# A change to a kernel

A Trainium2 kernel in raw Bass. Each change is traced through the code before it is run; then its result is given, and at the end why.

## The inputs

From the reference program:

~~~python
D_MODEL = 1024
BATCH = 1
SEQ = 256
DEPTH = 2
GRID_W = 64
CTX_LEN = 256
D_SSM = 512
SSM_GROUP = 16
N_SSM_GROUPS = D_SSM // SSM_GROUP
SSM_STATE = 64
D_CONV = 512
CONV_WIDTH = 31
CONV_PAD = CONV_WIDTH // 2
D_MIX = D_SSM + D_CONV
D_IN = D_SSM + 2 * D_CONV
D_FF = 2816
N_EXPERTS = 8
TOP_K = 2
D_FF_EXPERT = 2816
N_MOD = 6
EPS = 1e-6
DT_MIN = 1e-3
DT_MAX = 1e-1
kernel_name = "hybrid_s5_conformer_moe_dit"
~~~

The reference program's inputs, by name, type and shape:

~~~text
x: float32 [1, 256, 1024]
c: float32 [1, 1024]
ctx: float32 [1, 256, 1024]
c_ctx: float32 [1024]
w_ada: float32 [2, 1024, 6144]
b_ada: float32 [2, 6144]
g_pre_mix: float32 [2, 1024]
g_post_mix: float32 [2, 1024]
g_pre_ffn: float32 [2, 1024]
g_post_ffn: float32 [2, 1024]
w_in: float32 [2, 1024, 1536]
ssm_lam_re: float32 [2, 2, 32, 64]
ssm_lam_im: float32 [2, 2, 32, 64]
ssm_log_dt: float32 [2, 2, 32]
ssm_b_re: float32 [2, 2, 32, 64, 16]
ssm_b_im: float32 [2, 2, 32, 64, 16]
ssm_c_re: float32 [2, 2, 32, 16, 64]
ssm_c_im: float32 [2, 2, 32, 16, 64]
ssm_d: float32 [2, 512]
ssm_w_glu: float32 [2, 512, 512]
ssm_b_glu: float32 [2, 512]
conv_w: float32 [2, 31, 512]
conv_b: float32 [2, 512]
conv_ln_g: float32 [2, 512]
conv_ln_b: float32 [2, 512]
w_out: float32 [2, 1024, 1024]
ffn_w_gate: float32 [1, 1024, 2816]
ffn_w_up: float32 [1, 1024, 2816]
ffn_w_down: float32 [1, 2816, 1024]
moe_w_router: float32 [1, 1024, 8]
moe_b_router: float32 [1, 8]
moe_w_gate: float32 [1, 8, 1024, 2816]
moe_w_up: float32 [1, 8, 1024, 2816]
moe_w_down: float32 [1, 8, 2816, 1024]
~~~

## The kernel

This version passes the check below. Parts that the changes do not touch are left out, as marked.

~~~python
from contextlib import ExitStack
import concourse.bass as bass
from concourse import mybir
ALU = mybir.AluOpType
ACT = mybir.ActivationFunctionType
AX_X = mybir.AxisListType.X
F32 = mybir.dt.float32
I32 = mybir.dt.int32
U32 = mybir.dt.uint32
P = 128
HP = 64
TWO_PI = 6.283185307179586
# ... lines 13 to 18 left out
def hybrid_backbone(nc, x, c, ctx_in, c_ctx, w_ada, b_ada, g_pre_mix, g_post_mix, g_pre_ffn, g_post_ffn, w_in,
# ... lines 20 to 22 left out
    _, S, D = x.shape
    T = 2 * S
    L = w_ada.shape[0]
    KC = D // P
    DS = ssm_d.shape[1]
    MC = DS // P
    G, NS, GH = b_re.shape[2:]
# ... lines 30 to 34 left out
    CW = conv_w.shape[1]
    PAD = CW // 2
    FF = ffn_gate.shape[2]
    FN = FF // P
# ... lines 39 to 42 left out
    LAT = slice(S, T)
    ALL = slice(0, T)
    assert (S, D, L, DS, G, NS, GH, FN) == (256, 1024, 2, 512, 32, 64, 16, 22) and FE == FF
    with ExitStack() as stack:
        sems = {}
        def sem(name):
            if name not in sems:
                sems[name] = stack.enter_context(nc.semaphore(name))
            return sems[name]
# ... lines 52 to 54 left out
        aT = sb("aT", [P, KC, T])
# ... lines 56 to 60 left out
        ps = stack.enter_context(nc.psum_tensor("ps", [P, 8, 512], F32))
        def view(start, dims, names):
            size = 1
            for d in dims:
                size *= d
            return work[:, start:start + size].rearrange(f"p ({names}) -> p {names}", **dict(zip(names.split(), dims)))
# ... lines 67 to 75 left out
        T1 = view(14848, [G, 4, GH], "g i h")
        U = view(16896, [G, NJ], "g j")
        GO = view(16896, [MC, T], "m t")
# ... lines 79 to 92 left out
        hid = view(4608, [FN, T], "f t")
# ... lines 94 to 115 left out
        ones = sb("ones", [P, P])
        before = sb("before", [P, P])
        eyeh = sb("eyeh", [P, GH])
        eps_t = sb("eps_t", [P, 1])
        vT = sb("vT", [P, 112])
# ... lines 121 to 128 left out
        a1 = sb("a1", [P, 2, 64])
# ... lines 130 to 138 left out
        sq = sb("sq", [P, 2, T])
        std = sb("std", [P, T])
        rstd = sb("rstd", [P, T])
        sg = sb("sg", [P, 2, T])
# ... lines 143 to 191 left out
        def exchanged(l, m):
            return aT[:, MC + m, LAT if l else ALL].rearrange("p (i t) -> p i t", t=S)
        xin = aT[:, :, :].rearrange("p k t -> p (k t)").rearrange("p (i n) -> p i n", i=4)
        def slot(n):
# ... lines 196 to 201 stand in the diff
        def add_block(l, u, b):
            at["ada", l, u, b] = len(steps)
            steps.append([(0, 2, NU, w_ada[l, 2 * P * b:2 * P * b + 2 * P, NU * u:NU * u + NU]
                           .rearrange("(k p) n -> p k n", p=P))])
            used.append(("ada_done", BLOCKS * UNITS.index((l, u)) + b + 1))
# ... lines 207 to 212 left out
        for l in range(L):
            at["in", l] = len(steps)
            steps += [[cols(w_in[l], 512 * i, 512 * i + 512)] for i in range(3)]
            used += [(f"u_done{l}", 4), (f"vg_done{l}", MC), (f"vg_done{l}", MC)]
# ... lines 217 to 221 left out
            at["glu", l] = len(steps)
            steps += [[cols(w_glu[l], 0, DS)]]
            used += [(f"glu_done{l}", MC)]
            at["out", l] = len(steps)
            steps += [[cols(w_out[l], 512 * i, 512 * i + 512)] for i in range(2)]
# ... lines 227 to 236 stand in the diff
                add_unit(*UNITS[4])
        grouped = {at["glu", l]: w_glu[l] for l in range(L)}
        grouped.update({at["out", l] + i: w_out[l][:, 512 * i:512 * i + 512] for l in range(L) for i in range(2)})
        landed = []
        per_slot = [0, 0, 0]
        for n, s in enumerate(steps):
            per_slot[n % 3] += 16 * (len(s) if n not in grouped else MC + (grouped[n].shape[0] > DS))
            landed.append(per_slot[n % 3])
# ... lines 245 to 248 left out
        def weights(n, i=0):
            a, k, w, _ = steps[n][i]
            return slot(n)[:, a:a + k * w].rearrange("p (k w) -> p k w", k=k)
# ... lines 252 to 260 left out
        NC = len(CHUNK)
# ... lines 262 to 267 left out
        def width(i):
# ... lines 269 to 313 left out
        def _(sp):
            def load(n):
                if n >= 3:
                    name, count = used[n - 3]
                    sp.wait_ge(sem(name), count)
                if n in grouped:
                    src = by_group(grouped[n][0:DS], 0)
                    for k in range(MC):
                        sp.dma_start(weights(n)[:, k, :], src[k // 2, k % 2]).then_inc(sem(f"ring_in{n % 3}"), 16)
                    if grouped[n].shape[0] > DS:
                        sp.dma_start(weights(n)[:, MC:KC, :], grouped[n][DS:].rearrange("(k p) n -> p k n", p=P))\
                            .then_inc(sem(f"ring_in{n % 3}"), 16)
                    return
                for i, (_, _, _, src) in enumerate(steps[n]):
                    sp.dma_start(weights(n, i), src).then_inc(sem(f"ring_in{n % 3}"), 16)
# ... lines 329 to 335 left out
            sp.dma_start(rows_z[:, 2], lam_re.rearrange("l d (q a) p -> (l d q) (a p)", a=2)).then_inc(r, 16)
            sp.dma_start(rows_z[:, 3], lam_im.rearrange("l d (q a) p -> (l d q) (a p)", a=2)).then_inc(r, 16)
            sp.dma_start(load_dt, log_dt.rearrange("l d (q a) -> (l d q) a", a=2)).then_inc(r, 16)
            sp.dma_start(load_d, ssm_d.rearrange("l (g h) -> g l h", h=GH)).then_inc(r, 16)
            sp.dma_start(rows_v[96:96 + KC], c_ctx.rearrange("(c p) -> c p", p=P)).then_inc(r, 16)
            sp.dma_start(rows_v[96 + KC:96 + 2 * KC], c[0].rearrange("(c p) -> c p", p=P)).then_inc(r, 16)
            for i, src in enumerate((ctx_in, x)):
                sp.dma_start(xin[:, 2 * i:2 * i + 2, :], src[0].rearrange("(i p) n -> p i n", p=P)).then_inc(sem("x_in"), 16)
            def load_k(l, h, qq):
                n = 4 * l + 2 * h + qq
                R = R_of[qq]
                sp.wait_ge(sem("r_ready"), n + 1)
                if 2 * l + h:
                    sp.wait_ge(sem("y_chunks"), 2 * (2 * l + h))
# ... lines 350 to 356 left out
            k_after = {at["ada", 0, 1, 0]: [(0, 0, 0), (0, 0, 1)],
                       at["ada", 0, 2, 3]: [(0, 1, 0), (0, 1, 1)],
                       at["ada", 1, 2, 0]: [(1, 0, 0), (1, 0, 1)],
                       at["glu", 1]: [(1, 1, 0), (1, 1, 1)]}
            sp.wait_ge(sem("rows_in"), 16 * 13)
            sp.wait_ge(sem("more_rows_in"), 16 * 4)
            for n in range(len(steps)):
                load(n)
                if n == BLOCKS - 2:
                    sp.dma_start(early, w_ada[0, 2 * P * (BLOCKS - 1):2 * P * BLOCKS, 0:NU].rearrange("(k p) n -> p k n", p=P))\
                        .then_inc(sem("early_in"), 16)
                if n == at["in", 0]:
# ... lines 369 to 376 stand in the diff
                def load(n, i, src):
                    if n >= NBUF:
                        sp.wait_ge(sem("block_used"), n - NBUF + 1)
                    sp.dma_start(wblock(n)[:, :, 0:src.shape[2]], src.rearrange("e (k p) n -> p (e k) n", p=P))\
# ... lines 381 to 401 left out
            sp.wait_ge(sem("ftok_turned"), 4)
            sp.wait_ge(sem("ranked"), 1)
# ... lines 404 to 407 left out
            sp.wait_ge(sem("routed"), 1)
# ... lines 409 to 411 left out
            for i in range(2):
                sp.wait_ge(sem("rows_out"), i + 1)
                sp.dma_start(out[0, i * P:(i + 1) * P, :], hT[:, 4 * i:4 * i + 4, 0:S]).then_inc(sem("out_done"), 16)
            sp.wait_ge(sem("out_done"), 32)
        @block.gpsimd
        def _(pool):
# ... lines 418 to 424 left out
            pool.memset(ones[:], 1.0).then_inc(n, 1)
# ... lines 426 to 428 left out
            def load_c(l):
                for i, w in enumerate((c_re, c_im)):
# ... lines 431 to 437 left out
            pool.affine_select(out=before[:], in_=ones[:], compare_op=ALU.is_gt, fill=0.0, base=0,
                               pattern=[[1, P]], channel_multiplier=-1).then_inc(n, 1)
# ... lines 440 to 446 stand in the diff
                      allow_small_or_imprecise_dtypes=True).then_inc(sem("slots_counted"), 1)
            for k in range(KC):
# ... lines 449 to 451 left out
        def _(act):
# ... lines 453 to 468 left out
            act.activation(sc[:, :, 0:2].rearrange("p k s -> p s k"), vT[:, 96:112].rearrange("p (s k) -> p s k", s=2),
                           ACT.Silu).then_inc(sem("silu_c"), 1)
            for k in range(KC):
                act.wait_ge(sem("x_turned"), k + 1)
                act.activation(hT[:, k, :], ps[:, 3 + k % 4, :], ACT.Copy).then_inc(sem("x_copied"), 1)
# ... lines 474 to 477 left out
            def spread_in(l, h, qq, banks):
                n = quarter(l, h, qq)
                for i in range(4):
                    act.wait_ge(sem("w_turned"), 4 * n + i + 1)
                    act.activation(Wst[:, i // 2, i % 2, 4 * qq:4 * qq + 4, :],
                                   ps[:, banks[i], :].rearrange("p (q x) -> p q x", q=4), ACT.Copy).then_inc(sem("w_copied"), 1)
                for i in range(4):
                    d, r_ = i // 2, i % 2
                    b = Bb[:, r_, d, HQ * h + 4 * qq:HQ * h + 4 * qq + 4, :].rearrange("p q (s h) -> p q s h", s=1)
                    act.activation(table(h, qq, d)[:, r_].rearrange("p q (s h) -> p q s h", h=GH),
                                   b.broadcast_to([P, 4, CL, GH]), ACT.Copy).then_inc(sem("b_spread"), 1)
            def copy_u(l, i):
# ... lines 490 to 497 left out
                act.activation(dst[HP:P], src[:, 1], ACT.Copy).then_inc(sem(f"u_copied{l}"), 1)
# ... lines 499 to 505 left out
            def exchange(l, m):
                act.wait_ge(sem(f"gated{l}"), MC)
                for a in range(2):
                    to, fr = slice(HP * (1 - a), HP * (1 - a) + HP), slice(HP * a, HP * a + HP)
                    act.activation(exchanged(l, m)[to], apad[fr, m, l:2, PAD:PAD + S], ACT.Copy).then_inc(sem("exchanged"), 1)
            def sort_glu(l, k):
                n = at["glu", l]
                act.wait_ge(sem(f"ring_in{n % 3}"), landed[n])
# ... lines 514 to 526 left out
            def norm(n, src, ready):
                cs = norm_cols(n)
                for k in range(KC):
# ... lines 530 to 533 left out
                    act.activation(sq[:, i % 2, cs], src(k), ACT.Square, scale=D ** -0.5).then_inc(sem("sq_ready"), 1)
                root(n)
            def root(n):
                cs = norm_cols(n)
                act.wait_ge(sem("sq_used"), KC * n + KC)
                act.activation(std[:, cs], ps[:, 6, cs], ACT.Sqrt, bias=eps_t[:, 0:1]).then_inc(sem("std_ready"), 1)
            def shift(n):
                l, i = n // 4, 3 * (n % 4 // 2)
                for k in range(KC):
                    for j, (s, cols_) in enumerate(streams(norm_cols(n))):
                        act.wait_ge(sem(f"scaled{n}"), k * len(streams(norm_cols(n))) + j + 1)
                        act.activation(aT[:, k, cols_], aT[:, k, cols_], ACT.Identity,
                                       bias=modT[:, l, KC * i + k, s:s + 1]).then_inc(sem(f"a_ready{n}"), 1)
            def conv_out(l, m):
                act.wait_ge(sem("tap_used"), (l * MC + m + 1) * CW)
                n = T - S * l
                act.activation(aT[:, MC + m, S * l:T], ps[:, 7, 0:n], ACT.Identity,
                               bias=vT[:, 72 + MC * l + m:73 + MC * l + m])
                act.activation(apad[:, m, l:2, PAD:PAD + S], ps[:, 6, 0:n].rearrange("p (i t) -> p i t", t=S), ACT.Copy)\
                    .then_inc(sem(f"conv_copied{l}"), 1)
            root(0)
            for l in range(L):
                lat = LAT if l else ALL
                n0 = 4 * l
                if l:
                    norm(n0, lambda k: hT[:, k, norm_cols(n0)], lambda k: act.wait_ge(sem("h_ready3"), k + 1))
# ... lines 560 to 566 stand in the diff
                        o = X[:, i // 2, i % 2]
                        if i // 2:
                            o = o[:, ::-1]
                        act.activation(o, ps[:, i, :].rearrange("p (q i b) -> p i q b", i=NB, b=NB), ACT.Copy).then_inc(sem("x_states"), 1)
                def copy_r(h, qq, banks):
                    n = 4 * l + 2 * h + qq
                    for i in range(4):
                        act.wait_ge(sem("r_done"), 4 * n + 2 * (i // 2) + 2)
                        act.activation(R_of[qq][:, i // 2, i % 2], ps[:, banks[i], :].rearrange("p (q x) -> p q x", q=4),
                                       ACT.Copy).then_inc(sem("r_copied"), 1)
# ... lines 577 to 642 left out
                taps(l, 3, 8, CW - MC)
                last_taps(l)
                conv_out(l, 3)
# ... lines 646 to 677 stand in the diff
                act.activation(ftok[:, i // 2, 512 * (i % 2):512 * (i % 2) + 512], ps[:, i, :], ACT.Copy)\
                    .then_inc(sem("ftok_copied"), 1)
            act.wait_ge(sem("top2"), 1)
            act.activation(gw[:, :, 1:2], gw[:, :, 0:1], ACT.Exp).then_inc(sem("gate_exp"), 1)
            for i in range(4):
                act.wait_ge(sem("htok_turned"), i + 1)
                act.activation(htok[:, i // 2, 512 * (i % 2):512 * (i % 2) + 512], ps[:, i, :], ACT.Copy)\
                    .then_inc(sem("htok_copied"), 1)
            act.wait_ge(sem("gain_rows"), 1)
            act.activation(arow.rearrange("p (b n) -> p b n", b=2), ps[:, 6:8, :], ACT.Copy).then_inc(sem("arow_copied"), 1)
            def experts(ph):
# ... lines 689 to 694 left out
                for i in range(4):
                    act.wait_ge(sem("gates_turned"), 5 * ph + i + 1)
                    act.activation(Gt[:, 4 * (i // 2):4 * (i // 2) + 4, P * (i % 2):P * (i % 2) + P],
                                   ps[:, i, :].rearrange("p (r s) -> p r s", r=4), ACT.Copy).then_inc(sem("moved"), 1)
                act.wait_ge(sem("gates_turned"), 5 * ph + 5)
                act.activation(Gt[:, NE:NE + NW, :].rearrange("p r (t s) -> p t r s", t=2),
                               ps[:, 4, :].rearrange("p (t r s) -> p t r s", t=2, r=NW), ACT.Copy).then_inc(sem("moved"), 1)
                def copy_turned(i):
                    for j in range(parts(i)):
# ... lines 704 to 707 left out
                        act.activation(hTs[:, i % 2, t:t + nt, 0:rows],
                                       ps[:, 4, 0:P * nt].rearrange("p (t s) -> p t s", t=nt)[:, :, 0:rows],
                                       ACT.Copy).then_inc(sem("h_copied"), 1)
                def copy_y(p):
                    act.wait_ge(sem("block_used"), b0 + down_end[6 * p + 5])
                    if p0 + p:
                        act.wait_ge(sem("spread"), 4 * (p0 + p))
                    if p < NW:
                        last = act.activation(yH.rearrange("p (b n) -> p b n", b=2), ps[:, 5:7, :], ACT.Copy)
                    else:
                        act.activation(yH[:, 0:512], ps[:, 5, :], ACT.Copy)
                        for q in range(2):
                            last = act.activation(yB[TP * q:TP * q + TP, 256 * (q % 2):256 * (q % 2) + 256],
                                                  ps[TP * q:TP * q + TP, 6, 0:256], ACT.Copy)
                    last.then_inc(sem("y_ready"), 1)
# ... lines 723 to 745 left out
            act.activation(rms[:], ssq[:], ACT.Sqrt, bias=eps_t[:, 0:1]).then_inc(sem("rms_ready"), 1)
        @block.tensor
        def _(pe):
            def mm(o, lhs, rhs, start=True, stop=True):
                return pe.matmul(o, lhs, rhs, start=start, stop=stop)
            def turn(o, i, n=P):
                return pe.transpose(o, i, ident[0:n, 0:n])
            def step_in(n):
                pe.wait_ge(sem(f"ring_in{n % 3}"), landed[n])
# ... lines 755 to 776 left out
            def turn_c(l):
                pe.wait_ge(sem("c_in"), 16 * 32 * (l + 1))
                if l:
                    pe.wait_ge(sem("std_ready"), 3)
                for i in range(2):
                    for j in range(4):
                        last = turn(ps[:, 6 + i, P * j:P * j + P], Craw[:, i, j, :])
                    last.then_inc(sem("c_turned"), 1)
            def turn_in(l, h, qq, banks):
# ... lines 786 to 789 left out
                for i in range(4):
                    if banks[i] in banks[0:i]:
                        pe.wait_ge(sem("w_copied"), 4 * n + 1 + banks.index(banks[i]))
# ... lines 793 to 809 left out
            def norm(n, ks=range(KC)):
                cs = norm_cols(n)
                for k in ks:
                    pe.wait_ge(sem("sq_ready"), KC * n + k + 1)
                    mm(ps[:, 6, cs], ones[:], sq[:, (KC * n + k) % 2, cs], k == 0, k == KC - 1).then_inc(sem("sq_used"), 1)
# ... lines 815 to 834 left out
            pe.wait_ge(sem("mod"), 1)
# ... lines 836 to 838 left out
            def conv(l, m, k0=0, k1=CW):
# ... lines 840 to 845 left out
                for s in range(k0, k1):
                    k, i = ORDER[s], (l * MC + m) * CW + s
                    pe.wait_ge(sem("tap"), i + 1)
                    if k % 2 == 0:
                        for a in range(2):
                            last = mm(even[rows[a]], dgs[rows[a], i % 8, :], apad[rows[a], m, l:2, k:k + S], k == 0, k == CW - 1)
                    else:
# ... lines 853 to 855 left out
                        for a in range(2):
                            last = mm(odd[rows[1 - a], :, lo:hi], dgs[rows[a], i % 8, :],
                                      exchanged(l, m)[rows[a], :, lo + k - PAD:hi + k - PAD], k == PAD, k == CW - 2)
                    last.then_inc(sem("tap_used"), 1)
# ... lines 860 to 866 stand in the diff
                    if m >= 4:
                        pe.wait_ge(sem(f"y_copied{n}"), m - 3)
                    w = weights(w_at + m * P // width)
                    for k in range(nk):
                        if m == 0:
# ... lines 872 to 877 stand in the diff
                if l:
                    norm(n0)
                    for b in range(2, BLOCKS):
                        modulation(at["ada", 1, 1, b], b, 7)
                n_in = at["in", l]
                def project_u(i):
                    w = weights(n_in)
                    for k in range(KC):
                        if i == 0:
                            pe.wait_ge(sem(f"a_ready{n0}"), 2 * k + 2)
                        last = mm(ps[:, i, :], aT[:, k, i:T:4], w[:, k, :], k == 0, k == KC - 1)
# ... lines 889 to 895 stand in the diff
                        last = turn(ps[0:HP, i % 4, P * g:P * g + P], T1[:, 4 * i + g].rearrange("p i h -> p (i h)"))
                    last.then_inc(sem("u_turned"), 1)
                def project_vg(m, parts=(0, 1)):
                    for i in parts:
                        step_in(n_in + 1 + i)
                        if l == 0 and m >= 2:
                            pe.wait_ge(sem("gated0"), m - 1)
                        w = weights(n_in + 1 + i)
                        o = ps[:, 4 + m, S * i:S * i + S] if l else ps[:, 4 + i + 2 * (m % 2), :]
                        for k in range(KC):
                            last = mm(o, w[:, k, P * m:P * m + P], aT[:, k, lat], k == 0, k == KC - 1)
# ... lines 907 to 985 left out
                else:
                    project_u(0)
                    project_u(1)
                    pe.wait_ge(sem("mod"), 5)
# ... lines 990 to 1008 left out
                for m in range(MC):
                    last = mm(ps[:, 7, lat], ones[:], aT[:, MC + m, lat], m == 0, m == MC - 1)
# ... lines 1011 to 1015 left out
                for m in range(MC):
                    for k in range(MC):
                        last = mm(ps[:, m, lat], w[:, k, P * m:P * m + P], aT[:, k, lat], k == 0, k == MC - 1)
                    last.then_inc(sem(f"glu_done{l}"), 1)
# ... lines 1020 to 1029 stand in the diff
                        modulation(at["ada", 1, 0, b], b, 7)
                norm(n0 + 2)
# ... lines 1032 to 1056 stand in the diff
            pe.wait_ge(sem("router_in"), 32)
            for tt in range(2):
                tok = slice(S + P * tt, S + P * tt + P)
                for k in range(KC):
                    if tt == 0:
                        pe.wait_ge(sem("a_ready6"), k + 1)
                    mm(ps[:, 4, NE * tt:NE * tt + NE], aT[:, k, tok], wr[:, k, :], k == 0, False)
                last = mm(ps[:, 4, NE * tt:NE * tt + NE], ones[0:1, :], br[:], False, True)
            last.then_inc(sem("logits"), 1)
            for i in range(4):
                for k in range(4):
                    last = turn(ps[:, i, P * k:P * k + P], aT[:, 4 * (i % 2) + k, S + P * (i // 2):S + P * (i // 2) + P])
# ... lines 1069 to 1079 left out
            mm(ps[:, 5, 2 * NE:3 * NE], ones[:], mask[:, 1], False, True).then_inc(sem("counted"), 1)
# ... lines 1081 to 1085 left out
            def experts(ph):
# ... lines 1087 to 1123 left out
                def project_in(n, i, bank, between):
                    r, w = items[i][0], width(i)
                    for d in range(KC // 2):
                        pe.wait_ge(sem(f"block_in{n % NBUF}"), 16 * (n // NBUF + 1))
                        b = wblock(n)
                        for j in range(2):
                            k = 2 * d + j
                            if heavy(i):
                                lhs = xg[:, k, P * r:P * r + P]
                                mm(ps[:, bank, :], lhs, b[:, j, 0:512], k == 0, k == KC - 1)
                                last = mm(ps[:, bank + 1, 0:w - 512], lhs, b[:, j, 512:w], k == 0, k == KC - 1)
                            else:
                                lhs = xg[:, k, SLOT0[r]:SLOT0[r] + HP]
# ... lines 1137 to 1139 left out
                                if big(i):
                                    lhs = xg[:, k, SLOT0[r] + HP:SLOT0[r + 1]]
# ... lines 1142 to 1148 left out
                def project_out(n, i):
# ... lines 1150 to 1153 left out
                    for d in range(w // 256):
                        pe.wait_ge(sem(f"block_in{n % NBUF}"), 16 * (n // NBUF + 1))
                        b = wblock(n)
                        for j in range(2):
                            t = 2 * d + j
                            first, end = c == 0 and t == 0, c == NC - 1 and t == w // P - 1
# ... lines 1160 to 1173 left out
                def spread(p, q, bank):
# ... lines 1175 to 1181 left out
                    if p < NW:
                        mm(o, Gt[:, p, tok], yH[:, 512 * g:512 * g + 512], True, False)
                        mm(o, Gt[half, NH + p, tok], yL[half, :], False, True).then_inc(sem("spread"), 1)
# ... lines 1185 to 1187 left out
                    mm(o, Gt[half, NH + p, tok], yL[half, :], False, True).then_inc(sem("spread"), 1)
# ... lines 1189 to 1218 left out
        def _(dve):
# ... lines 1220 to 1247 left out
            dve.tensor_copy(vT[:], ps[:, 0, 0:112]).then_inc(sem("par"), 1)
            dve.tensor_copy(bT[:], ps[:, 0, 128:128 + L * NM]).then_inc(sem("par"), 1)
            for l in range(L):
                for b, k in ((1, 0), (2, 1)):
                    src = ps[:, b, 256 * (b - 1):256 * (b - 1) + MC * L * CW].rearrange("p (m k) -> p m k", m=MC)
                    taken = slice(l * CW + k, (l + 1) * CW, 2)
                    dve.tensor_copy(cwT[:, :, taken], src[:, :, taken]).then_inc(sem("par"), 1)
# ... lines 1255 to 1267 left out
            for k in range(KC):
# ... lines 1269 to 1271 left out
                stt(sq[:, k % 2, :], hT[:, k, :], 1.0 / D, hT[:, k, :], ALU.mult, ALU.mult).then_inc(sem("sq_ready"), 1)
# ... lines 1273 to 1372 left out
            def modulate(l, u, bank, rows):
# ... lines 1374 to 1377 left out
                tt_(modT[:, l, m0:m0 + 2 * KC, :], rows.rearrange("p (m s) -> p m s", s=32)[:, :, 0:2],
                    bT[:, NM * l + m0:NM * l + m0 + 2 * KC].rearrange("p (m s) -> p m s", s=1).broadcast_to([P, 2 * KC, 2]),
                    ALU.add).then_inc(sem("mod"), 1)
                dve.wait_ge(sem("mod"), n + 1)
# ... lines 1382 to 1438 left out
            def norm(n):
                cs = norm_cols(n)
# ... lines 1441 to 1449 left out
            def add_back(n, y):
                norm(n)
                ss = streams(norm_cols(n))
                for k in range(KC):
                    for s, cs in ss:
                        stt(y(k, cs), y(k, cs), amp[:, n // 4, n % 4, k, s:s + 1], rstd[:, cs], ALU.mult, ALU.mult)\
                            .then_inc(sem(f"y_scaled{n}"), 1)
                    if k:
                        dve.wait_ge(sem(f"y_scaled{n}"), len(ss) * k)
                        cs = norm_cols(n)
                        tt_(hT[:, k - 1, cs], hT[:, k - 1, cs], y(k - 1, cs), ALU.add).then_inc(sem(f"h_ready{n}"), 1)
# ... lines 1461 to 1470 stand in the diff
                    v = table[:].rearrange("p r (l d q) -> p r l d q", l=L, d=2)[:, r, l, :, qs]
                    return v.rearrange("p d (q b) -> p d q b", b=1)
# ... lines 1473 to 1475 left out
                mark(dve.tensor_copy(kre, coef(a1, 0).broadcast_to(shape)))
# ... lines 1477 to 1519 left out
                for d in range(2):
                    for r in range(2):
                        for i in range(2):
                            g = gpre[:, d, r if i == 0 else 1 - r].rearrange("p q (i b) -> p q i b", i=1).broadcast_to(shape)
                            k = aw[:, i, l, d, qs].rearrange("p q (i b) -> p q i b", b=1).broadcast_to(shape)
                            made = mark(tt_(prods[2 * r + i], g, k, ALU.mult))
# ... lines 1526 to 1538 left out
            for l in range(L):
                lat = LAT if l else ALL
# ... lines 1541 to 1580 left out
                recur(l, 1, within=lambda: toeplitz(l, 1, 0), after=lambda: toeplitz(l, 1, 1))
# ... lines 1582 to 1585 left out
                conv_sum(2)
                modulate(l, 2, ADA_BANK[l, 2], rowsT)
                conv_sum(3)
# ... lines 1589 to 1621 stand in the diff
            dve.memset(hT[:, :, 0:S], 0.0).then_inc(sem("spread_zeroed"), 1)
            dve.wait_ge(sem("logits"), 1)
            link(dve.tensor_copy(lg[:], ps[:, 4, 0:2 * NE].rearrange("p (i e) -> p i e", i=2)))
# ... lines 1625 to 1634 left out
            tt_(gw[:, :, 0:1], top[:, :, 1:2], top[:, :, 0:1], ALU.subtract).then_inc(sem("top2"), 1)
# ... lines 1636 to 1700 left out
            def experts(ph):
                b0, i0, p0 = ph * n_blocks, ph * NI, ph * NH
                def copy_y(p):
                    dve.wait_ge(sem("block_used"), b0 + down_end[6 * p + 5])
                    if p0 + p:
                        dve.wait_ge(sem("spread"), 4 * (p0 + p))
                    if p >= NW:
                        for q in range(2, 4):
                            dve.tensor_copy(yB[TP * q:TP * q + TP, 256 * (q % 2):256 * (q % 2) + 256],
                                            ps[TP * q:TP * q + TP, 6, 0:256])
                    dve.tensor_copy(yL, ps[:, 7, :]).then_inc(sem("y_ready"), 1)
# ... lines 1712 to 1758 left out
def kernel(**inputs):
# ... lines 1760 to 1765 left out
    for name in _INS:
        a = _np.ascontiguousarray(inputs[name])
        arrays[f"in_{name}_dram"] = a
        args.append(nc.dram_tensor(f"in_{name}_dram", a.shape, _mybir.dt.from_np(a.dtype), kind="ExternalInput").ap())
    for i, (shape, dtype) in enumerate(_OUTS):
        dt = _mybir.dt.from_np(_np.dtype(dtype))
        args.append(nc.dram_tensor(f"out_{i}_dram", shape, dt, kind="ExternalOutput").ap())
# ... lines 1773 to 1776 left out
~~~

## The check

Each version is built for the chip and then run in the instruction-level simulator with its race detector on. The run must end, and the outputs must be finite and agree with the reference within bounds. A version can fail by a data race, a semaphore race, a deadlock, NaN or inf, wrong values, a read of memory that it has not written, or a refusal by the build. The simulator fills memory that was never written with NaN and refuses most reads of bytes that still belong to an earlier tile.

## Change 1, to the kernel above

~~~diff
--- before.py
+++ after.py
@@ -196,6 +196,21 @@
             return ring[:, (n % 3) * SLOT:(n % 3 + 1) * SLOT]
         def cols(w, a, b, at=0):
             return at, w.shape[0] // P, b - a, w[:, a:b].rearrange("(k p) n -> p k n", p=P)
+        FU = FN // 2
+        FH = KC // 2
+        Sums = view(0, [2, 4, FH, P], "j s k m")
+        Tsum = view(15872, [3, FH, 2, P], "n k i t")
+        by_half = lambda v: v.rearrange("p (i h t) -> p i h t", i=2, h=2)
+        B_of = aT[:].rearrange("p k (i h t) -> p k i h t", i=2, h=2)
+        def T_of(n):
+            return B_of[:, 0:FH, :, 1, :] if n == 3 else Tsum[:, {1: 0, 2: 1, 4: 2}[n]]
+        PRODUCTS = (1, 5, 2, 6, 3, 7, 4)
+        def product(b, n):
+            return ps[:, PRODUCTS.index(n), 256 * (b % 2):256 * (b % 2) + 256].rearrange("p (i t) -> p i t", i=2)
+        def carried(b, n):
+            return sq[:, b % 2, 256 * n:256 * n + 256].rearrange("p (i t) -> p i t", i=2)
+        def made(b, n):
+            return 7 * b + PRODUCTS.index(n) + 1
         NU = 2 * D
         BLOCKS = 4
         steps, used, at = [], [], {}
@@ -227,10 +242,11 @@
             used += [(f"y_done{4 * l + 1}", 4 * i + 4) for i in range(2)]
             if l == 0:
                 add_unit(*UNITS[3])
-                for i in range(FN // 2):
+                for i in range(FU):
                     at["ffn", i] = len(steps)
-                    steps.append([cols(ffn_gate[0], 256 * i, 256 * i + 256), cols(ffn_up[0], 256 * i, 256 * i + 256, 2048)])
-                    used.append(("ffn_done", 2 * i + 2))
+                    steps.append([cols(w, FF // 2 * h + P * i, FF // 2 * h + P * i + P, 2048 * j + 1024 * h)
+                                  for j, w in enumerate((ffn_gate[0], ffn_up[0])) for h in range(2)])
+                    used.append(("ffn_p", 14 * i + 14))
                 at["down"] = len(steps)
                 steps += [[cols(ffn_down[0], P * i, P * i + P)] for i in range(KC)]
                 used += [("y_done3", i + 1) for i in range(KC)]
@@ -369,8 +385,8 @@
                     load_b(0)
                 for part in k_after.get(n, ()):
                     load_k(*part)
-                if n == at["ffn", 3]:
-                    sp.wait_ge(sem("y_done1"), KC)
+                if n == at["down"] + 2:
+                    sp.wait_ge(sem("ffn_p"), 14 * FU)
                     load_b(1)
             def experts(ph, expert):
                 n = ph * n_blocks
@@ -440,7 +456,7 @@
             pool.wait_ge(n, 6)
             pool.wait_ge(sem("mod"), 1)
             load_c(0)
-            pool.wait_ge(sem("y_done1"), KC)
+            pool.wait_ge(sem("ffn_p"), 14 * FU)
             load_c(1)
             pool.wait_ge(sem("h_ready5"), KC)
             pool.iota(iota_s, pattern=[[1, NSLOTS]], base=0, channel_multiplier=0,
@@ -560,7 +576,7 @@
                 shift(n0)
                 def copy_t1(i):
                     act.wait_ge(sem(f"u_done{l}"), i + 1)
-                    act.activation(T1[:, :, i, :], ps[:, i, :].rearrange("p (g h) -> p g h", h=GH), ACT.Copy).then_inc(sem(f"t1_copied{l}"), 1)
+                    act.activation(T1[:, :, i, :], ps[:, i, :].rearrange("p (g h) -> p g h", h=GH), ACT.Copy).then_inc(sem("t1_copied"), 1)
                 def copy_x(h):
                     for i in range(4):
                         act.wait_ge(sem("x_done"), 4 * (2 * l + h) + i + 1)
@@ -646,32 +662,37 @@
                 copy_yt(1)
                 gelu(1)
                 for m in range(MC):
-                    act.wait_ge(sem(f"centred{l}"), m + 1)
+                    act.wait_ge(sem("centred"), MC * l + m + 1)
                     if m >= 2:
-                        act.wait_ge(sem(f"ln_used{l}"), m - 1)
+                        act.wait_ge(sem("ln_used"), MC * l + m - 1)
                     act.activation(sq[:, m % 2, lat], aT[:, MC + m, lat], ACT.Square, scale=DS ** -0.5).then_inc(sem("ln_sq"), 1)
-                act.wait_ge(sem(f"ln_used{l}"), MC)
+                act.wait_ge(sem("ln_used"), MC * l + MC)
                 act.activation(std[:, lat], ps[:, 6, lat], ACT.Sqrt, bias=eps_t[:, 0:1]).then_inc(sem("ln_std"), 1)
                 for m in range(MC):
                     act.wait_ge(sem(f"glu_done{l}"), m + 1)
                     if m >= 2:
-                        act.wait_ge(sem(f"glu_used{l}"), m - 1)
+                        act.wait_ge(sem("glu_used"), MC * l + m - 1)
                     act.activation(sg[:, m % 2, lat], ps[:, m, lat], ACT.Sigmoid,
-                                   bias=vT[:, 64 + MC * l + m:65 + MC * l + m]).then_inc(sem(f"glu_sig{l}"), 1)
+                                   bias=vT[:, 64 + MC * l + m:65 + MC * l + m]).then_inc(sem("glu_sig"), 1)
                 for m in range(MC):
-                    act.wait_ge(sem(f"ln_scaled{l}"), m + 1)
+                    act.wait_ge(sem("ln_scaled"), MC * l + m + 1)
                     act.activation(aT[:, MC + m, lat], aT[:, MC + m, lat], ACT.Silu,
                                    scale=vT[:, 80 + MC * l + m:81 + MC * l + m],
-                                   bias=vT[:, 88 + MC * l + m:89 + MC * l + m]).then_inc(sem(f"cv_ready{l}"), 1)
+                                   bias=vT[:, 88 + MC * l + m:89 + MC * l + m]).then_inc(sem("cv_ready"), 1)
                 norm(n0 + 1, lambda k: yE[:, k, lat], lambda k: act.wait_ge(sem(f"y_copied{n0 + 1}"), k + 1))
                 norm(n0 + 2, lambda k: hT[:, k, lat], lambda k: act.wait_ge(sem(f"h_ready{n0 + 1}"), k + 1))
                 shift(n0 + 2)
                 if l == 0:
-                    for i in range(FN):
-                        act.wait_ge(sem("ffn_done"), i + 1)
-                        if i >= 2:
-                            act.wait_ge(sem("hid_ready"), i - 1)
-                        act.activation(sg[:, i % 2, :], ps[:, 2 * (i % 3), :], ACT.Silu).then_inc(sem("ffn_silu"), 1)
+                    for b in range(2 * FU):
+                        if b >= 2:
+                            act.wait_ge(sem("ffn_c"), 7 * b - 7)
+                        for i, n in enumerate((1, 5)):
+                            act.wait_ge(sem("ffn_p"), made(b, n))
+                            act.activation(carried(b, i), product(b, n), ACT.Copy).then_inc(sem("ffn_t"), 1)
+                        if b % 2 == 0:
+                            for i, n in enumerate((4, 7)):
+                                act.wait_ge(sem("ffn_c"), 7 * b + n)
+                                act.activation(sg[:, i, :], sg[:, i, :], ACT.Silu).then_inc(sem("ffn_silu"), 1)
                     norm(3, lambda k: aT[:, k, :], lambda k: act.wait_ge(sem("y_copied3"), k + 1))
             for i in range(4):
                 act.wait_ge(sem("ftok_turned"), i + 1)
@@ -860,7 +881,33 @@
                     if s in placed.get((l, m), ()):
                         layer, u, b = placed[l, m][s]
                         modulation(at["ada", layer, u, b], b, ADA_BANK[layer, u])
-            def project(n, w_at, width, rhs, ready, nk, cs):
+            def strassen_in():
+                def make(b, n, lhs, rhs):
+                    if b == 0 and n >= 4:
+                        pe.wait_ge(sem("ffn_tokens"), {5: 1, 6: 2, 7: 3, 4: 4}[n])
+                    for k in range(FH):
+                        if b == 0 and n <= 2:
+                            pe.wait_ge(sem("a_ready2"), 2 * (k if n == 1 else FH + k) + 2)
+                        last = mm(product(b, n), lhs(k), rhs(k), k == 0, k == FH - 1)
+                    last.then_inc(sem("ffn_p"), 1)
+                for b in range(2 * FU):
+                    i, j = b // 2, b % 2
+                    if j == 0:
+                        step_in(at["ffn", i])
+                    if b >= 2:
+                        pe.wait_ge(sem("ffn_c"), 7 * b - 7)
+                    a1, a2 = weights(at["ffn", i], 2 * j), weights(at["ffn", i], 2 * j + 1)
+                    s1, s2, s3, s4 = [Sums[:, j, n] for n in range(4)]
+                    make(b, 1, lambda k: a1[:, k, :], lambda k: B_of[:, k, :, 0, :])
+                    pe.wait_ge(sem("ffn_s"), 4 * b + 1)
+                    make(b, 5, lambda k: s1[:, k, :], lambda k: T_of(1)[:, k])
+                    make(b, 2, lambda k: a1[:, FH + k, :], lambda k: B_of[:, FH + k, :, 0, :])
+                    pe.wait_ge(sem("ffn_s"), 4 * b + 4)
+                    make(b, 6, lambda k: s2[:, k, :], lambda k: T_of(2)[:, k])
+                    make(b, 3, lambda k: s4[:, k, :], lambda k: B_of[:, FH + k, :, 1, :])
+                    make(b, 7, lambda k: s3[:, k, :], lambda k: T_of(3)[:, k])
+                    make(b, 4, lambda k: a2[:, FH + k, :], lambda k: T_of(4)[:, k])
+            def project(n, w_at, width, rhs, ready, nk, cs, between=None):
                 for m in range(KC):
                     if m * P % width == 0:
                         step_in(w_at + m * P // width)
@@ -872,6 +919,8 @@
                             ready(k)
                         last = mm(ps[:, m % 4, cs], w[:, k, m * P % width:m * P % width + P], rhs(k), k == 0, k == nk - 1)
                     last.then_inc(sem(f"y_done{n}"), 1)
+                    if between and m == 2:
+                        between()
             for l in range(L):
                 lat = LAT if l else ALL
                 n0 = 4 * l
@@ -889,7 +938,7 @@
                     last.then_inc(sem(f"u_done{l}"), 1)
                 def turn_u(i):
                     if i < 4:
-                        pe.wait_ge(sem(f"t1_copied{l}"), 4)
+                        pe.wait_ge(sem("t1_copied"), 4 * l + 4)
                     else:
                         pe.wait_ge(sem(f"u_copied{l}"), i - 3)
                     for g in range(4):
@@ -1020,10 +1069,10 @@
                     if m == 1:
                         for j in range(MC):
                             pe.wait_ge(sem("ln_sq"), MC * l + j + 1)
-                            mm(ps[:, 6, lat], ones[:], sq[:, j % 2, lat], j == 0, j == MC - 1).then_inc(sem(f"ln_used{l}"), 1)
+                            mm(ps[:, 6, lat], ones[:], sq[:, j % 2, lat], j == 0, j == MC - 1).then_inc(sem("ln_used"), 1)
                 pe.wait_ge(sem("go_ready"), l + 1)
                 project(n0 + 1, at["out", l], 512, lambda k: GO[:, k, lat] if k < MC else aT[:, k, lat],
-                        lambda k: pe.wait_ge(sem(f"cv_ready{l}"), k - MC + 1) if k >= MC else None, KC, lat)
+                        lambda k: pe.wait_ge(sem("cv_ready"), MC * l + k - MC + 1) if k >= MC else None, KC, lat)
                 norm(n0 + 1)
                 if l == 0:
                     for b in range(2):
@@ -1032,25 +1081,12 @@
                 if l == 0:
                     for b in range(2, BLOCKS):
                         modulation(at["ada", 1, 0, b], b, 7)
-                    for i in range(FN):
-                        n = at["ffn", i // 2]
-                        if i % 2 == 0:
-                            step_in(n)
-                        if i >= 3:
-                            pe.wait_ge(sem("hid_ready"), i - 2)
-                        for j in range(2):
-                            w = weights(n, j)
-                            for k in range(KC):
-                                if i == 0 and j == 0:
-                                    pe.wait_ge(sem("a_ready2"), 2 * k + 2)
-                                last = mm(ps[:, 2 * (i % 3) + j, :], w[:, k, P * (i % 2):P * (i % 2) + P], aT[:, k, :],
-                                          k == 0, k == KC - 1)
-                        last.then_inc(sem("ffn_done"), 1)
-                        if i == 12:
-                            pe.wait_ge(sem("mod"), 4)
-                            turn_c(1)
+                    strassen_in()
+                    def tables():
+                        pe.wait_ge(sem("mod"), 4)
+                        turn_c(1)
                     pe.wait_ge(sem("hid_ready"), FN)
-                    project(3, at["down"], P, lambda k: hid[:, k, :], lambda k: None, FN, ALL)
+                    project(3, at["down"], P, lambda k: hid[:, k, :], lambda k: None, FN, ALL, tables)
                     norm(3)
                     for b in range(2):
                         modulation(at["ada", 1, 1, b], b, 7)
@@ -1461,10 +1497,12 @@
                 dve.wait_ge(sem(f"y_scaled{n}"), len(ss) * KC)
                 cs = norm_cols(n)
                 tt_(hT[:, KC - 1, cs], hT[:, KC - 1, cs], y(KC - 1, cs), ALU.add).then_inc(sem(f"h_ready{n}"), 1)
-            def copy_y(n, y):
+            def copy_y(n, y, between=None):
                 for m in range(KC):
                     dve.wait_ge(sem(f"y_done{n}"), m + 1)
                     dve.tensor_copy(y(m, norm_cols(n)), ps[:, m % 4, norm_cols(n)]).then_inc(sem(f"y_copied{n}"), 1)
+                    if between:
+                        between(m)
             def recur(l, h, within=None, after=None):
                 qs = slice(HQ * h, HQ * h + HQ)
                 def coef(table, r):
@@ -1589,33 +1627,87 @@
                 dve.wait_ge(sem("ln_sum"), l + 1)
                 link(ts_(rstd[:, lat], ps[:, 7, lat], 1.0 / DS, None, ALU.mult))
                 for m in range(MC):
-                    tt_(aT[:, MC + m, lat], aT[:, MC + m, lat], rstd[:, lat], ALU.subtract).then_inc(sem(f"centred{l}"), 1)
+                    tt_(aT[:, MC + m, lat], aT[:, MC + m, lat], rstd[:, lat], ALU.subtract).then_inc(sem("centred"), 1)
                 dve.wait_ge(sem("ln_std"), l + 1)
-                dve.wait_ge(sem(f"centred{l}"), MC)
+                dve.wait_ge(sem("centred"), MC * l + MC)
                 link(dve.reciprocal(rstd[:, lat], std[:, lat]))
                 for m in range(MC):
-                    tt_(aT[:, MC + m, lat], aT[:, MC + m, lat], rstd[:, lat], ALU.mult).then_inc(sem(f"ln_scaled{l}"), 1)
+                    tt_(aT[:, MC + m, lat], aT[:, MC + m, lat], rstd[:, lat], ALU.mult).then_inc(sem("ln_scaled"), 1)
                 for m in range(MC):
-                    dve.wait_ge(sem(f"glu_sig{l}"), m + 1)
-                    tt_(GO[:, m, lat], aT[:, m, lat], sg[:, m % 2, lat], ALU.mult).then_inc(sem(f"glu_used{l}"), 1)
-                dve.wait_ge(sem(f"glu_used{l}"), MC)
+                    dve.wait_ge(sem("glu_sig"), MC * l + m + 1)
+                    tt_(GO[:, m, lat], aT[:, m, lat], sg[:, m % 2, lat], ALU.mult).then_inc(sem("glu_used"), 1)
+                dve.wait_ge(sem("glu_used"), MC * l + MC)
                 ts_(tick[:], eps_t[:], 0.0, None, ALU.mult).then_inc(sem("go_ready"), 1)
                 copy_y(n0 + 1, lambda k, cs: yE[:, k, cs])
                 add_back(n0 + 1, lambda k, cs: yE[:, k, cs])
                 dve.wait_ge(sem(f"h_ready{n0 + 1}"), KC)
                 scale(n0 + 2)
                 if l == 0:
-                    for i in range(FN):
-                        dve.wait_ge(sem("ffn_silu"), i + 1)
-                        tt_(hid[:, i, :], sg[:, i % 2, :], ps[:, 2 * (i % 3) + 1, :], ALU.mult).then_inc(sem("hid_ready"), 1)
-                        if i == 2:
+                    def weight_sums(b):
+                        n, j = at["ffn", b // 2], b % 2
+                        if j == 0:
+                            dve.wait_ge(sem(f"ring_in{n % 3}"), landed[n])
+                        if b >= 2:
+                            dve.wait_ge(sem("ffn_p"), made(b - 2, 7))
+                        a11, a12 = [weights(n, 2 * j)[:, FH * h:FH * h + FH, :] for h in range(2)]
+                        a21, a22 = [weights(n, 2 * j + 1)[:, FH * h:FH * h + FH, :] for h in range(2)]
+                        o = [Sums[:, j, i] for i in range(4)]
+                        tt_(o[0], a21, a22, ALU.add).then_inc(sem("ffn_s"), 1)
+                        tt_(o[2], a11, a21, ALU.subtract).then_inc(sem("ffn_s"), 1)
+                        dve.wait_ge(sem("ffn_s"), 4 * b + 1)
+                        tt_(o[1], o[0], a11, ALU.subtract).then_inc(sem("ffn_s"), 1)
+                        dve.wait_ge(sem("ffn_s"), 4 * b + 3)
+                        tt_(o[3], a12, o[1], ALU.subtract).then_inc(sem("ffn_s"), 1)
+                    def combine(b, out, a, of, after=0, product_of=None):
+                        if product_of:
+                            dve.wait_ge(sem("ffn_p"), made(b, product_of))
+                        if after:
+                            dve.wait_ge(sem("ffn_c"), 7 * b + after)
+                        tt_(out, a, of, ALU.add).then_inc(sem("ffn_c"), 1)
+                    weight_sums(0)
+                    dve.wait_ge(sem("a_ready2"), 2 * KC)
+                    first, second = [[B_of[:, FH * j:FH * j + FH, :, h, :] for h in range(2)] for j in range(2)]
+                    tt_(T_of(1), first[1], first[0], ALU.subtract).then_inc(sem("ffn_tokens"), 1)
+                    dve.wait_ge(sem("ffn_tokens"), 1)
+                    tt_(T_of(2), second[1], T_of(1), ALU.subtract).then_inc(sem("ffn_tokens"), 1)
+                    tt_(T_of(3), second[1], first[1], ALU.subtract).then_inc(sem("ffn_tokens"), 1)
+                    dve.wait_ge(sem("ffn_tokens"), 2)
+                    tt_(T_of(4), second[0], T_of(2), ALU.subtract).then_inc(sem("ffn_tokens"), 1)
+                    for b in range(2 * FU):
+                        i, j = b // 2, b % 2
+                        if b + 1 < 2 * FU:
+                            weight_sums(b + 1)
+                        if b == 4:
                             modulate(1, 0, 7, rowsT)
-                        if i == 14:
+                        if i and j == 0:
+                            dve.wait_ge(sem("hid_ready"), 2 * i)
+                        first, second = (hid[:, i, :], hid[:, FU + i, :]) if j else (sg[:, 0, :], sg[:, 1, :])
+                        c11, c12 = [by_half(first)[:, :, h] for h in range(2)]
+                        c21, c22 = [by_half(second)[:, :, h] for h in range(2)]
+                        sum1, p5 = carried(b, 0), carried(b, 1)
+                        dve.wait_ge(sem("ffn_t"), 2 * b + 2)
+                        combine(b, c11, product(b, 2), sum1, product_of=2)
+                        combine(b, sum1, product(b, 6), sum1, after=1, product_of=6)
+                        combine(b, c12, product(b, 3), p5, product_of=3)
+                        combine(b, c12, c12, sum1, after=3)
+                        combine(b, sum1, product(b, 7), sum1, after=4, product_of=7)
+                        if j:
+                            dve.wait_ge(sem("ffn_silu"), 2 * i + 1)
+                            tt_(first, first, sg[:, 0, :], ALU.mult).then_inc(sem("hid_ready"), 1)
+                        combine(b, c22, p5, sum1, after=5)
+                        combine(b, c21, product(b, 4), sum1, product_of=4)
+                        if j:
+                            dve.wait_ge(sem("ffn_silu"), 2 * i + 2)
+                            dve.wait_ge(sem("ffn_c"), 7 * b + 7)
+                            tt_(second, second, sg[:, 1, :], ALU.mult).then_inc(sem("hid_ready"), 1)
+                    dve.wait_ge(sem("hid_ready"), FN)
+                    def tables(m):
+                        if m == 2:
                             load_b(1)
                             load_c(1)
-                        if i == 16:
+                        if m == 3:
                             out_table(1, 0)
-                    copy_y(3, lambda k, cs: aT[:, k, cs])
+                    copy_y(3, lambda k, cs: aT[:, k, cs], tables)
                     add_back(3, lambda k, cs: aT[:, k, cs])
                     dve.wait_ge(sem("h_ready3"), KC)
             dve.memset(yB, 0.0).then_inc(sem("spread_zeroed"), 1)
~~~

### Trace

1. Hunks in order.
   - The shared definitions add `Sums` (work 0:4096), `Tsum` (15872:18944), in-place `T_of(3)` in `aT`, products in banks 0 to 6 by halves, and `carried` in `sq`.
   - FFN steps become four column pieces, released by `ffn_p`.
   - SP and Pool load B and C of layer 1 after `ffn_p` 154.
   - Seven per-layer semaphores become single ones with `MC * l` offsets.
   - ACT, PE and DVE get a 22-trip loop.
   - `turn_c(1)`, `load_b(1)`, `load_c(1)` and `out_table(1, 0)` move into the down projection.

2. Spaces. `Sums` is 2·4·4·128 = 4096 elements. `hid` is 4608 + 22·512 = 15872, exactly where `Tsum` starts. `Tsum` is 3·4·2·128 = 3072, ending at 18944, where `GO` ends too (16896 + 2048). The views stay disjoint. `GO` was last read by `project(1)`, which precedes `a_ready2`, and `Tsum` is written after `dve.wait_ge(sem("a_ready2"), 2 * KC)`. Where `yE`, `rowsT` and the raw B and C tiles lie is left out.

3. Weights. For i = 0 the pieces start at 0, 1024, 2048 and 3072, each 8·128 wide. `weights(n, 2*j+h)` gives j = gate/up and h = output half. Features 128i and 1408 + 128i go to `hid[:, i]` and `hid[:, 11+i]`. The down projection reads rows 128k, so the mapping agrees. `landed` counts `16 * len(s)`, now 64.

4. Is the algebra right? S1 = A21+A22, S3 = A11−A21, S2 = S1−A11, S4 = A12−S2. T1 = B12−B11, T2 = B22−T1, T3 = B22−B12, T4 = B21−T2. This T4 has the sign opposite to the usual one, so C21 needs +P4. The combines give C11 = P2+P1, U2 = P6+P1, C12 = P3+P5+U2, U3 = U2+P7, C22 = P5+U3, C21 = P4+U3. The signs match.

5. T3 overwrites B12. T1 is the only other reader, and T3 follows `dve.wait_ge(sem("ffn_tokens"), 1)`. PE products 1, 2 and 3 read B11, B21 and B22. Product 7 waits for `ffn_tokens` 3, and T3 is the third increment. Product 4 waits for 4.

6. `Sums`. The increment order is S1, S3, S2, S4. PE waits 4b+1 before S1 and 4b+4 before S2, S4 and S3. The write for b waits `made(b - 2, 7)`: at b = 2 that is 6, and product 7 is the sixth made. Product 4 uses raw `a2`, so no later reader of `Sums` remains. Ring slot reuse waits 14i+14, which covers product 4 of b = 2i+1. DVE's reads of that slot precede it through `ffn_s`.

7. `carried` and products. ACT at b = 2 waits `ffn_c` 7, so b = 0 is fully combined before `sq[:, 0]` is rewritten. At b = 21 it waits 140, all of b = 0..19. PE has the same wait before writing the same half-bank; ACT's reads are covered because DVE first waited `ffn_t` 2b+2. For b = 0 and 1, `sq` was last read by norm 2, before `root(2)`, earlier in ACT's queue.

8. DVE hazards within b. `sum1` is rewritten after `ffn_c` 7b+1, the in-place C12 waits 7b+3, U3 waits 7b+4 and C22 waits 7b+5, which also covers C21. Each combine has one PSUM input at most, which is legal. The VectorE page warns that a same-engine read after write needs a semaphore, and every such pair here has one. The `first` product follows the wait for 7b+4; `second` waits 7b+7.

9. `sg`. ACT applies Silu at 7b+4 and 7b+7. DVE uses it after `ffn_silu` 2i+1 and 2i+2. At the next even b, `dve.wait_ge(sem("hid_ready"), 2 * i)` closes the reuse: i = 1 waits 2, i = 10 waits 20. The final count is 22 = FN.

10. Can the loop stall? At b, DVE first runs `weight_sums(b+1)`, waiting `made(b-1, 7)`. PE reaches that after `ffn_c` 7(b−2), which is already done. At odd b the next chunk must have landed; its load waits only for the chunk three steps before. ACT's Silu waits need nothing from later ACT work. No cycle appears.

11. Two trips share a bank: product (b, n) takes columns 0:256 and (b+1, n) takes 256:512. Does `start` of one damage the other? The PSUM page says `first_mm` clears bits over the bank, not data, and each group has finished on PE before the next starts there. Values survive.

12. Can PE write (b+1, n) while ACT or DVE reads (b, n) in that bank? PE's wait `7 * b - 7` covers trip b−2 only, so no semaphore orders neighbours. The PSUM page states a collision per bank × quadrant, even for disjoint columns. PE returns to a bank seven products later, 28 fp32 matmuls of 256 columns, while the reads follow soon after each product. Even when DVE is held by a late chunk, PE is held by `step_in` of the same chunk, then starts at bank 0, already drained by ACT; DVE needs four sums before reading bank 2, PE two whole products before writing it. The bytes are disjoint, so this is not a byte race. The exposure is an unenforced bank order that timing appears to keep, and it stays the main doubt.

13. Down projection. PE waits `hid_ready` 22 before banks 0 to 3 are reused, so all product reads are over. At m = 2 `turn_c(1)` writes banks 6 and 7: bank 6's last product has been combined, and bank 7's modulation is covered by `mod` 4. DVE runs `load_c(1)` after its own copy 2. PE's m = 7 needs `y_copied3` 4, issued after `load_c(1)`, which needs only `turn_c`, already issued at m = 2. `norm(3)` then writes bank 6 after that copy. No cycle.

14. SP at `at["down"] + 2` waits 14·11 = 154; load 2 of down already needs 14·10+14 = 154. Pool waits the same. PE reaches 154 without layer-1 tables. Whether `out_table` shares scratch with ACT's `sq` during norm 3 is in lines left out.

15. Merged semaphores. `t1_copied` waits 4l+4. `centred`, `ln_used`, `glu_sig`, `glu_used`, `ln_scaled` and `cv_ready` each have four increments per layer by one engine, and the waits carry 4l. For l = 1, m = 2, `ln_used` waits 5, the first of layer 1. Names drop by 8 and rise by 5, so the semaphore budget shrinks.

16. Weighing. Arithmetic, counts, buffer reuse and progress close on printed lines. The riskiest new access is DVE's read of one half-bank while PE may write the other; `pe.wait_ge(sem("ffn_c"), 7 * b - 7)` protects the same bytes, and the seven-bank rotation keeps the bank accesses apart in time. The forecast is a pass, with a bank conflict as the likeliest failure.

Verdict before the run: it passes the check (chance of passing: 68 in 100).

### Result

The version failed with a data race.

~~~text
PsumBankConflict: PSUM bank conflict (core 0): PE WRITE(ps) and the earlier Activation READ(ps) both use PSUM bank 0, partitions 0-31, and nothing orders them: the earlier instruction is Activation instruction #323 and engine PE is only synchronized with Activation instructions through #322.
Prior Instruction I-3765 : ACT Activation wait:S[ffn_p]>=1 out=[dt.float32@sq_set:[[1024, 128], [1, 256]]] in=[dt.float32@ps_set:[[4096, 128], [1, 256]], 0, 1, 0] func=ActivationFunctionType.Copy  update:S[ffn_t]++1
Current Instruction I-6454 :  PE Matmult out=[dt.float32@ps_set+256:[[4096, 128], [1, 256]]] in=[dt.float32@aT_set:[[4096, 128], [256, 2], [1, 128]], dt.float32@ring_set+2048:[[16384, 128], [1, 128]]] start_tensor_calc=True stop_tensor_calc=False tile_size=(128, 128) tile_position=(0, 0) 
~~~

## Trying a fix

Step 12 found this: bank 0, partitions 0-31, is written by PE at `ps_set+256`, product (1, 1), while Activation #323 (`ffn_p` >= 1) reads product (0, 1); PE is ordered only through #322. All seven banks need waits on trip b-1's readers, through `ffn_t` or `ffn_c`.

~~~diff
--- before.py
+++ after.py
@@ -884,4 +884,8 @@
             def strassen_in():
                 def make(b, n, lhs, rhs):
+                    if b:
+                        name, count = {1: ("ffn_t", 2 * b - 1), 5: ("ffn_t", 2 * b), 2: ("ffn_c", 7 * b - 6), 6: ("ffn_c", 7 * b - 5),
+                                       3: ("ffn_c", 7 * b - 4), 7: ("ffn_c", 7 * b - 2), 4: ("ffn_c", 7 * b)}[n]
+                        pe.wait_ge(sem(name), count)
                     if b == 0 and n >= 4:
                         pe.wait_ge(sem("ffn_tokens"), {5: 1, 6: 2, 7: 3, 4: 4}[n])
~~~

Each product now waits for its bank's previous reader: copies 2b-1 and 2b, or combines 7b-6, 7b-5, 7b-4, 7b-2 and 7b. Those readers need only products through trip b-1 and `weight_sums(b)`, which waits for `made(b - 2, 7)`, so no cycle appears. No space or semaphore is added. The moved layer-1 table work, whose scratch is in left-out lines, could still hide a second race or wrong values. Chance of passing: 77 in 100.

The patched version passed the check.

The run confirms that ordering each product behind the previous trip's reader of its bank satisfies the check; the patched version was not run on a chip. The patch cures the fault and gives up PE running into a bank whose other half is still unread. `7 * b - 7` is now implied by product (b-1, 4)'s wait. The forecast's "only" is false: these readers can also need `ring_in` and `ffn_silu`; neither closes a cycle.

## Why change 1 failed

The deciding rule stands in the message and in the Trainium skill's PSUM page: order engines by bank × quadrant, not by address. The original kernel had `pe.wait_ge(sem("hid_ready"), i - 2)` before each reuse of a bank pair.

A chip is exposed too. Bank 0 has six products between, but `ffn_s` 4b+8, where PE is waiting for it, releases PE into bank 3 of trip b+1 just as DVE begins trip b's combines, which read banks 2 and 3. An overlap there raises `PSUM_COLLISION` and can corrupt reads (likely, not run).

The trace in hindsight. Step 12 wrote "no semaphore orders neighbours", then discounted it: "The bytes are disjoint, so this is not a byte race", and "timing appears to keep" the order. The check tracks order by PSUM bank as well as by bytes, and a checker that looks for ordering does not credit elapsed time.

The timing argument does not hold either. Its 28 matmuls run from the start of one product to the start of the next in the same bank; a read can begin only at the product's end, which leaves six products, 24 matmuls. "DVE needs four sums before reading bank 2" misses that PE's product 6 of trip b+1 waits for those same sums, so both engines can be released together.

Step 7 is right only for bytes: "the same half-bank" is protected, the other half of the bank is not. Step 16 repeats the unsupported claim that the rotation "keeps the bank accesses apart in time", and lets a missing order between all neighbouring trips stand behind a forecast of a pass. The name count in step 15, 8 gone and 5 new, holds.

To carry over. When a PSUM double buffer is made from two column halves of one bank on the same partitions, look for a semaphore path from every ACT or DVE read of one half to PE's next write in the other, starting with the trip before the reuse wait begins. Neither disjoint columns nor a long rotation of banks replaces that path.
